# A change to a kernel

A Trainium2 kernel in Tile. Each change is traced through the code before it is run; then its result is given, and at the end why.

## The inputs

From the reference program:

~~~python
D_MODEL = 4096
BATCH = 1
SEQ = 256
DEPTH = 1
CHUNK = 64
Q_BLOCK = 128
MIX_WIDTH = D_MODEL
FOX_WIDTH = D_MODEL // 4
SSD_WIDTH = 3 * D_MODEL // 8
GDN_WIDTH = MIX_WIDTH - FOX_WIDTH - SSD_WIDTH
FOX_HEAD_DIM = 128
FOX_HEADS = FOX_WIDTH // FOX_HEAD_DIM
SSD_HEAD_DIM = 64
SSD_HEADS = SSD_WIDTH // SSD_HEAD_DIM
SSD_GROUPS = 4
SSD_HEADS_PER_GROUP = SSD_HEADS // SSD_GROUPS
SSD_STATE = 128
SSD_CONV_DIM = SSD_WIDTH + 2 * SSD_GROUPS * SSD_STATE
GDN_HEAD_DIM = 128
GDN_HEADS = GDN_WIDTH // GDN_HEAD_DIM
CONV_WIDTH = 4
EPS = 1e-6
IN_SIZES = (
    3 * FOX_WIDTH,
    FOX_HEADS,
    FOX_WIDTH,
    SSD_CONV_DIM,
    SSD_WIDTH,
    SSD_HEADS,
    3 * GDN_WIDTH,
    GDN_WIDTH,
    GDN_HEADS,
    GDN_HEADS,
)
IN_WIDTH = sum(IN_SIZES)
IN_SPLIT_POINTS = tuple(int(v) for v in np.cumsum(IN_SIZES)[:-1])
kernel_name = "hybrid_fox_ssd_gdn_parallel_heads"
_first_inputs = setup_inputs
_narrow_inputs = setup_inputs
~~~

The reference program's inputs, by name, type and shape:

~~~text
x: float32 [1, 256, 4096]
norm_w: float32 [1, 4096]
w_in: float32 [1, 4096, 14392]
w_out: float32 [1, 4096, 4096]
fox_b_f: float32 [1, 8]
fox_q_norm_w: float32 [1, 128]
fox_k_norm_w: float32 [1, 128]
fox_out_norm_w: float32 [1, 128]
ssd_conv_w: float32 [1, 4, 2560]
ssd_conv_b: float32 [1, 2560]
ssd_dt_bias: float32 [1, 24]
ssd_A_log: float32 [1, 24]
ssd_D: float32 [1, 24]
ssd_norm_w: float32 [1, 1536]
gdn_conv_w: float32 [1, 4, 4608]
gdn_dt_bias: float32 [1, 12]
gdn_A_log: float32 [1, 12]
gdn_norm_w: float32 [1, 128]
~~~

## The kernel

This version passes the check below.

~~~python
from contextlib import ExitStack
import numpy as np
import concourse.bass as bass
import concourse.tile as tile
from concourse import mybir
from concourse._compat import with_exitstack
F32 = mybir.dt.float32
F32R = mybir.dt.float32r
F16 = mybir.dt.float16
BF16 = mybir.dt.bfloat16
I32 = mybir.dt.int32
AF = mybir.ActivationFunctionType
ALU = mybir.AluOpType
AX = mybir.AxisListType
P = 128
D = 4096
T = 256
KT = 32
CK = 2
EPS = 1e-6
BIG = -1.0e30
HG = 4
FOX0, FOXF, FOXZ = 0, 3072, 3080
XS, BM, CM, SZ, SDT = 4104, 5640, 6152, 6664, 8200
GQ, GK, GV, GZ, GB, GA = 8224, 9760, 11296, 12832, 14368, 14380
NDT, NGA, NFF, NBE = 24, 12, 8, 12
NSP = NDT + NGA + NFF
NG = NSP + NBE
GATES = [(SDT, NDT), (GA, NGA), (FOXF, NFF), (GB, NBE)]
UNITS = []
for _g in range(3):
    for _n, _o in (("gq", GQ), ("gk", GK), ("gv", GV), ("gz", GZ)):
        UNITS.append((f"{_n}{_g}", _o + 512 * _g))
UNITS += [("sB", BM), ("sC", CM)]
UNITS += [(f"sx{_u}", XS + 512 * _u) for _u in range(3)]
UNITS += [(f"sz{_u}", SZ + 512 * _u) for _u in range(3)]
for _g in range(2):
    for _n, _o in (("fq", 0), ("fk", 1024), ("fv", 2048)):
        UNITS.append((f"{_n}{_g}", FOX0 + _o + 512 * _g))
UNITS += [(f"fz{_g}", FOXZ + 512 * _g) for _g in range(2)]
INW = NG + 512 * len(UNITS)
CUTS = [498] * 4 + [496] * 25
assert sum(CUTS) == INW == 14392
C_NW = 0
C_GCW = C_NW + KT
C_SCW = C_GCW + 36 * 4
C_SCB = C_SCW + 20 * 4
C_GN = C_SCB + 20
C_FQ = C_GN + 1
C_FK = C_FQ + 1
C_FO = C_FK + 1
C_SN = C_FO + 1
C_BIAS = C_SN + 12
C_ALOG = C_BIAS + NSP
C_SD = C_ALOG + NDT + NGA
NPRM = C_SD + NDT
M_ID, M_U, M_SL, M_SU = 0, 128, 256, 384
NCST = 512
LEVELS = (1, 2, 4, 8, 16, 32, 64)
def _consts():
    i = np.arange(P)
    ident = np.eye(P, dtype=np.float32)
    u = (i[:, None] <= i[None, :]).astype(np.float32)
    sl = (i[:, None] > i[None, :]).astype(np.float32)
    su = (i[:, None] < i[None, :]).astype(np.float32)
    cst = np.concatenate([ident, u, sl, su], axis=1)
    lev = np.zeros((P, len(LEVELS), P), np.float16)
    for n, b in enumerate(LEVELS):
        same = (i[:, None] // (2 * b)) == (i[None, :] // (2 * b))
        lev[:, n] = same & ((i[:, None] // b) % 2 == 0) & ((i[None, :] // b) % 2 == 1)
    return cst, lev
@with_exitstack
def tile_hybrid(ctx: ExitStack, tc: tile.TileContext, x, xT, w, wo, prm, cst, lev, out):
    nc = tc.nc
    cp = ctx.enter_context(tc.tile_pool(name="const", bufs=1))
    wp = ctx.enter_context(tc.tile_pool(name="wstream", bufs=3))
    hp = ctx.enter_context(tc.tile_pool(name="heads", bufs=1))
    sp = ctx.enter_context(tc.tile_pool(name="small", bufs=4))
    pp = ctx.enter_context(tc.tile_pool(name="psproj", bufs=3, space=bass.MemoryType.PSUM))
    ph = ctx.enter_context(tc.tile_pool(name="pshead", bufs=5, space=bass.MemoryType.PSUM))
    def r4(shape, dt=F32, name="r4"):
        return hp.tile(shape, dt, tag="r4", name=name, bufs=8)
    def t2(shape, dt=F32, name="t2"):
        return hp.tile(shape, dt, tag="t2", name=name, bufs=10)
    def h1(shape, name="h1"):
        return hp.tile(shape, F16, tag="h1", name=name, bufs=8)
    def small(n, name="sm", bufs=4):
        return sp.tile([P, n], F32, tag=f"{name}", name=name, bufs=bufs)
    def bank(name="bank"):
        return ph.tile([P, 512], F32, tag="bank", name=name)
    def v4(ap, n=4):
        return ap.rearrange("p (h c) -> p h c", h=n)
    def bc(ap, n):
        return ap.unsqueeze(2).broadcast_to([P, ap.shape[1], n])
    def mid(ap, n):
        return ap.unsqueeze(1).broadcast_to([P, n, ap.shape[1]])
    prm_s = cp.tile([P, NPRM], F32, name="prm_s")
    nc.scalar.dma_start(out=prm_s, in_=prm)
    cst_s = cp.tile([P, NCST], F32, name="cst_s")
    nc.scalar.dma_start(out=cst_s, in_=cst)
    lev_s = cp.tile([P, len(LEVELS), P], F16, name="lev_s")
    nc.scalar.dma_start(out=lev_s, in_=lev)
    ident = cst_s[:, M_ID:M_ID + P]
    U = cst_s[:, M_U:M_U + P]
    SL = cst_s[:, M_SL:M_SL + P]
    SU = cst_s[:, M_SU:M_SU + P]
    xh = [None] * KT
    xl = [None] * KT
    def load_x(j0):
        xr = r4([P, 4, T], name="xr")
        nc.scalar.dma_start(out=xr, in_=xT.rearrange("(p j) t -> p j t", p=P)[:, j0:j0 + 4, :])
        for jj in range(4):
            j = j0 + jj
            sc = prm_s[:, C_NW + j:C_NW + j + 1]
            h = cp.tile([P, T], F32R, tag=f"xh{j}", name=f"xh{j}")
            lo = cp.tile([P, T], F32R, tag=f"xl{j}", name=f"xl{j}")
            nc.scalar.activation(h, xr[:, jj, :], AF.Copy, scale=sc)
            nc.vector.scalar_tensor_tensor(out=lo, in0=xr[:, jj, :], scalar=sc, in1=h.bitcast(F32),
                                           op0=ALU.mult, op1=ALU.subtract)
            xh[j], xl[j] = h, lo
    def panel(src, n, before=None, lhs=None):
        ps = [pp.tile([P, 512], F32, tag="proj", name="proj") for _ in range(2)]
        for c in range(0, KT, CK):
            if before is not None:
                before(c)
            wr = wp.tile([P, CK, 512], F32, tag="wr", name="wr", bufs=3)
            nc.sync.dma_start(out=wr[:, :, :n], in_=src[:, c:c + CK, :])
            for j in range(CK):
                k = c + j
                wh = wp.tile([P, 512], F32R, tag="wh", name="wh")
                wl = wp.tile([P, 512], F32R, tag="wl", name="wl")
                nc.scalar.copy(wh[:, :n], wr[:, j, :n])
                nc.vector.tensor_tensor(out=wl[:, :n], in0=wr[:, j, :n], in1=wh[:, :n].bitcast(F32),
                                        op=ALU.subtract)
                a, b = (xh[k], xl[k]) if lhs is None else lhs(k)
                for tb in range(2):
                    ts = slice(tb * P, tb * P + P)
                    nc.tensor.matmul(ps[tb][:, :n], a[:, ts], wh[:, :n], start=k == 0, stop=False)
                    nc.tensor.matmul(ps[tb][:, :n], b[:, ts], wh[:, :n], start=False, stop=False)
                    nc.tensor.matmul(ps[tb][:, :n], a[:, ts], wl[:, :n], start=False, stop=k == KT - 1)
        return ps
    def rsqrt(v, n, name, bufs=2):
        y = small(n, f"{name}_y", bufs)
        t = small(n, f"{name}_t", bufs)
        nc.vector.tensor_scalar(out=t.bitcast(I32), in0=v.bitcast(I32), scalar1=1, scalar2=None,
                                op0=ALU.arith_shift_right)
        nc.vector.tensor_scalar(out=y.bitcast(I32), in0=t.bitcast(I32), scalar1=-1.0, scalar2=1597463007.0,
                                op0=ALU.mult, op1=ALU.add)
        for _ in range(3):
            nc.vector.tensor_tensor(out=t, in0=y, in1=y, op=ALU.mult)
            nc.vector.tensor_tensor(out=t, in0=t, in1=v, op=ALU.mult)
            nc.vector.tensor_scalar(out=t, in0=t, scalar1=-0.5, scalar2=1.5, op0=ALU.mult, op1=ALU.add)
            nc.vector.tensor_tensor(out=y, in0=y, in1=t, op=ALU.mult)
        return y
    def affine(dst, src, mul, add):
        nc.vector.tensor_scalar(out=dst, in0=src, scalar1=mul, scalar2=add, op0=ALU.mult, op1=ALU.add)
    st = {}
    def input_norm():
        part = cp.tile([P, 8], F32, name="part")
        for tb in range(2):
            for q in range(4):
                xt = r4([P, 1024], name="xt")
                nc.sync.dma_start(out=xt, in_=x[tb * P:tb * P + P, q * 1024:(q + 1) * 1024])
                sq = r4([P, 1024], name="xsq")
                nc.scalar.activation(sq, xt, AF.Square, accum_out=part[:, tb * 4 + q:tb * 4 + q + 1])
        ss = cp.tile([P, 2], F32, name="ss")
        nc.vector.tensor_reduce(out=ss, in_=v4(part, 2), op=ALU.add, axis=AX.X)
        affine(ss, ss, 1.0 / D, EPS)
        st["rstd"] = rsqrt(ss, 2, "xn", 1)
    def const_tiles():
        idb = cp.tile([P, P], BF16, name="idb")
        nc.vector.tensor_copy(idb, ident)
        idh = cp.tile([P, P], F16, name="idh")
        nc.vector.tensor_copy(idh, ident)
        mneg = cp.tile([P, P], BF16, name="mneg")
        nc.vector.tensor_scalar_mul(mneg, SL, BIG)
        slr = cp.tile([P, 2 * P], F32R, name="slr")
        nc.vector.tensor_scalar(out=slr[:, 0:P], in0=SL, scalar1=0.0, scalar2=1.0, op0=ALU.mult, op1=ALU.add)
        nc.vector.tensor_copy(slr[:, P:2 * P], SL)
        st.update(idb=idb, idh=idh, mneg=mneg, slr=slr)
    raw = {}
    def gates():
        gr = raw["gates"]
        pre = cp.tile([P, 2, NSP], F32, name="pre")
        nc.vector.tensor_tensor(out=pre, in0=gr[:, :, 0:NSP], in1=mid(prm_s[:, C_BIAS:C_BIAS + NSP], 2), op=ALU.add)
        f0 = NDT + NGA
        nc.vector.tensor_scalar_mul(pre[:, :, f0:NSP], pre[:, :, f0:NSP], -1.0)
        pf = pre.rearrange("p a b -> p (a b)")
        n = 2 * NSP
        ab = small(n, "g_ab", 1)
        nc.vector.scalar_tensor_tensor(out=ab, in0=pf, scalar=-1.0, in1=pf, op0=ALU.mult, op1=ALU.max)
        e = small(n, "g_e", 1)
        nc.scalar.activation(e, ab, AF.Exp, scale=-1.0)
        be = cp.tile([P, 2, NBE], F32, name="be")
        nc.scalar.activation(be, gr[:, :, NSP:NG], AF.Exp, scale=-1.0)
        ea = cp.tile([P, NSP], F32, name="ea")
        nc.vector.memset(ea[:, f0:NSP], -1.0)
        nc.scalar.activation(ea[:, 0:f0], prm_s[:, C_ALOG:C_ALOG + f0], AF.Exp)
        nc.vector.tensor_scalar_mul(ea[:, 0:f0], ea[:, 0:f0], -1.0)
        u = small(n, "g_u", 1)
        nc.vector.tensor_scalar_add(u, e, 1.0)
        res = small(n, "g_r", 1)
        nc.vector.scalar_tensor_tensor(out=res, in0=u, scalar=-1.0, in1=e, op0=ALU.add, op1=ALU.subtract)
        ru = small(n, "g_ru", 1)
        nc.vector.reciprocal(ru, u)
        nc.vector.tensor_tensor(out=res, in0=res, in1=ru, op=ALU.mult)
        lu = small(n, "g_lu", 1)
        nc.scalar.activation(lu, u, AF.Ln)
        nc.vector.tensor_tensor(out=lu, in0=lu, in1=res, op=ALU.subtract)
        spl = cp.tile([P, 2, NSP], F32, name="spl")
        nc.vector.scalar_tensor_tensor(out=spl.rearrange("p a b -> p (a b)"), in0=pf, scalar=0.0, in1=lu,
                                       op0=ALU.max, op1=ALU.add)
        ga = cp.tile([P, 2, NSP], F32, name="ga")
        nc.vector.tensor_tensor(out=ga, in0=spl, in1=mid(ea, 2), op=ALU.mult)
        gh = cp.tile([P, 2, NSP], F32R, name="gh")
        nc.vector.tensor_copy(gh, ga)
        gl = cp.tile([P, 2, NSP], F32R, name="gl")
        nc.vector.tensor_tensor(out=gl, in0=ga, in1=gh.bitcast(F32), op=ALU.subtract)
        nc.vector.tensor_scalar_add(be, be, 1.0)
        nc.vector.reciprocal(be, be)
        nbe = cp.tile([P, 2, NBE], F32, name="nbe")
        nc.vector.tensor_scalar_mul(nbe, be, -1.0)
        ps = bank("gps")
        nc.tensor.matmul(ps[:, 0:f0], U, ga[:, 1, 0:f0], start=True, stop=True)
        nc.tensor.matmul(ps[:, f0:2 * f0], SL, ga[:, 0, 0:f0], start=True, stop=True)
        dec = cp.tile([P, 2, f0], F32, name="dec")
        nc.scalar.activation(dec.rearrange("p a b -> p (a b)"), ps[:, 0:2 * f0], AF.Exp)
        st.update(spl=spl, ga=ga, gh=gh, gl=gl, be=be, nbe=nbe, gam=dec[:, 0, :], tail=dec[:, 1, :])
    def decay(tb, c0, n):
        g = [None, None]
        for i, src in enumerate((st["gh"], st["gl"])):
            g[i] = hp.tile([P, n, P], F32R, tag=f"G{i}", name=f"G{i}", bufs=1)
            nc.gpsimd.tensor_tensor(out=g[i], in0=mid(U, n), in1=bc(src[:, tb, c0:c0 + n].bitcast(F32), P),
                                    op=ALU.mult)
        ps = bank("dps")
        o = ps[:, 0:n * P]
        nc.tensor.matmul(o, st["slr"][:, P:2 * P], g[0].rearrange("p a b -> p (a b)"), start=True, stop=False)
        nc.tensor.matmul(o, st["slr"][:, P:2 * P], g[1].rearrange("p a b -> p (a b)"), start=False, stop=False)
        nc.tensor.matmul(o, st["idb"], mid(st["mneg"], n), start=False, stop=True)
        dt = t2([P, n, P], name="dmat")
        nc.scalar.activation(dt.rearrange("p a b -> p (a b)"), o, AF.Exp)
        return dt
    def conv_unit(src, cw, dst, bias=None):
        acc = r4([P, 4, T], name="acc")
        for pr in range(2):
            ps = bank("cps")
            for i in range(2):
                ct = 2 * pr + i
                for tb in range(2):
                    nc.tensor.transpose(ps[:, i * T + tb * P:i * T + tb * P + P],
                                        src[:, tb, ct * P:ct * P + P], ident)
            for i in range(2):
                ct = 2 * pr + i
                q = ps[:, i * T:(i + 1) * T]
                wc = [prm_s[:, cw + ct * 4 + j:cw + ct * 4 + j + 1] for j in range(4)]
                b = 0.0 if bias is None else prm_s[:, bias + ct:bias + ct + 1]
                nc.scalar.activation(acc[:, ct, :], q, AF.Identity, scale=wc[3], bias=b)
                for j in (2, 1, 0):
                    s = 3 - j
                    nc.vector.scalar_tensor_tensor(out=acc[:, ct, s:], in0=q[:, 0:T - s], scalar=wc[j],
                                                   in1=acc[:, ct, s:], op0=ALU.mult, op1=ALU.add)
        if dst is None:
            dst = acc
        nc.scalar.activation(dst, acc, AF.Silu)
        return dst
    def sumsq(dst, src):
        n, c = src.shape[1], src.shape[2]
        sq = t2([P, n, c], name="sq")
        nc.scalar.activation(sq, src, AF.Square)
        nc.vector.tensor_reduce(out=dst, in_=sq, op=ALU.add, axis=AX.X)
    mix = [None] * KT
    def to_mix(src, kt0, ncol, step=0):
        n = src[0].shape[1]
        for i0 in range(0, n, 2):
            m = min(2, n - i0)
            ps = bank("mps")
            for i in range(m):
                for tb in range(2):
                    nc.tensor.transpose(ps[:, i * T + tb * P:i * T + tb * P + P], src[tb][:, i0 + i, :], ident)
            for i in range(m):
                kt = kt0 + i0 + i
                if kt < 24:
                    mt = cp.tile([P, T], F32, name=f"mix{kt}")
                else:
                    if kt % 4 == 0:
                        st["fmix"] = hp.tile([P, 4, T], F32, tag="xtok", name=f"fmix{kt}", bufs=3)
                    mt = st["fmix"][:, kt % 4, :]
                c = ncol + step * (i0 + i)
                nc.scalar.activation(mt, ps[:, i * T:(i + 1) * T], AF.Copy, scale=prm_s[:, c:c + 1])
                mix[kt] = mt
    def gated_norm(ot, c, z):
        for tb in range(2):
            for h in range(HG):
                nc.vector.scalar_tensor_tensor(out=ot[tb][:, h, :], in0=ot[tb][:, h, :],
                                               scalar=c[:, tb * HG + h:tb * HG + h + 1],
                                               in1=z[:, tb, h * P:h * P + P], op0=ALU.mult, op1=ALU.mult)
    gd = {}
    def gdn_qkv(name, g):
        src = raw.pop(f"{name}{g}")
        cw = C_GCW + 4 * ({"gq": 0, "gk": 12, "gv": 24}[name] + 4 * g)
        if name == "gq":
            kq = [r4([P, HG, 2, P], name=f"kq{tb}") for tb in range(2)]
            acc = conv_unit(src, cw, None)
            for tb in range(2):
                nc.gpsimd.tensor_copy(kq[tb][:, :, 1, :], acc[:, :, tb * P:tb * P + P])
            ss = small(16, "ssqk", 2)
            for tb in range(2):
                ps = bank("qps")
                for h in range(HG):
                    nc.tensor.transpose(ps[:, h * P:h * P + P], kq[tb][:, h, 1, :], ident)
                sumsq(ss[:, 8 + 4 * tb:12 + 4 * tb], v4(ps))
            gd.update(kq=kq, ss=ss)
        elif name == "gk":
            kc = conv_unit(src, cw, None)
            ss = gd["ss"]
            kp = []
            for tb in range(2):
                ps = bank("kps")
                for h in range(HG):
                    nc.tensor.transpose(ps[:, h * P:h * P + P], kc[:, h, tb * P:tb * P + P], ident)
                sumsq(ss[:, 4 * tb:4 * tb + 4], v4(ps))
                kp.append(ps)
            nc.vector.tensor_scalar_add(ss, ss, EPS)
            rs = rsqrt(ss, 16, "rsqk")
            for tb in range(2):
                kn = t2([P, HG, P], name="kn")
                nc.vector.tensor_tensor(out=kn, in0=v4(kp[tb]), in1=bc(rs[:, 4 * tb:4 * tb + 4], P), op=ALU.mult)
                ps = bank("knps")
                for h in range(HG):
                    nc.tensor.transpose(ps[:, h * P:h * P + P], kn[:, h, :], ident)
                nc.scalar.copy(gd["kq"][tb][:, :, 0, :], v4(ps))
                if tb == 0:
                    kt = t2([P, HG, P], name="ktail")
                    c0 = NDT + HG * g
                    nc.gpsimd.tensor_tensor(out=kt, in0=kn, in1=bc(st["tail"][:, c0:c0 + HG], P), op=ALU.mult)
                    gd["ktail"] = kt
            gd["rs"] = rs
        else:
            vc = conv_unit(src, cw, None)
            vt = []
            for tb in range(2):
                ps = bank("vps")
                for h in range(HG):
                    nc.tensor.transpose(ps[:, h * P:h * P + P], vc[:, h, tb * P:tb * P + P], ident)
                v = t2([P, HG, P], name="vt")
                nc.scalar.copy(v, v4(ps))
                vt.append(v)
            gd["vt"] = vt
            gdn_core(g)
    def gdn_solve(tb, g):
        kq = gd["kq"][tb]
        dm = decay(tb, NDT + HG * g, HG)
        ds = t2([P, HG, P], name="ds")
        nc.gpsimd.tensor_tensor(out=ds, in0=dm, in1=mid(SU, HG), op=ALU.mult)
        qk = t2([P, HG, P], name="qk")
        m32 = t2([P, HG, P], name="m32")
        for pr in range(2):
            ps = bank("kkps")
            pv = ps.rearrange("p (h a c) -> p h a c", h=2, a=2)
            for i in range(2):
                h = 2 * pr + i
                nc.tensor.matmul(ps[:, i * T:(i + 1) * T], kq[:, h, 0, :], kq[:, h, :, :], start=True, stop=True)
            hs = slice(2 * pr, 2 * pr + 2)
            nc.vector.tensor_tensor(out=qk[:, hs, :], in0=pv[:, :, 1, :], in1=dm[:, hs, :], op=ALU.mult)
            for i in range(2):
                h = 2 * pr + i
                nc.vector.scalar_tensor_tensor(out=m32[:, h, :], in0=pv[:, i, 0, :],
                                               scalar=st["be"][:, tb, HG * g + h:HG * g + h + 1],
                                               in1=ds[:, h, :], op0=ALU.mult, op1=ALU.mult)
        m16 = h1([P, HG, P], name="m16")
        nc.scalar.copy(m16, m32)
        idh = st["idh"]
        tn = tt = None
        for n, b in enumerate(LEVELS):
            last = n == len(LEVELS) - 1
            mb = h1([P, HG, P], name="mb")
            nc.vector.tensor_tensor(out=mb, in0=m16, in1=mid(lev_s[:, n, :], HG), op=ALU.mult)
            if n == 0:
                ps = bank("aps")
                for h in range(HG):
                    nc.tensor.matmul(ps[:, h * P:h * P + P], mb[:, h, :], idh, start=True, stop=True)
                tn, tt = h1([P, HG, P], name="tn"), h1([P, HG, P], name="tt")
                nc.vector.tensor_tensor(out=tn, in0=mid(ident, HG), in1=v4(ps), op=ALU.subtract)
                nc.vector.tensor_tensor(out=tt, in0=mid(idh, HG), in1=mb, op=ALU.subtract)
                continue
            yp = bank("yps")
            for h in range(HG):
                nc.tensor.matmul(yp[:, h * P:h * P + P], mb[:, h, :], tn[:, h, :], start=True, stop=True)
            y = h1([P, HG, P], name="y")
            nc.scalar.copy(y, v4(yp))
            zp, zq = bank("zps"), bank("zqs")
            for h in range(HG):
                nc.tensor.matmul(zp[:, h * P:h * P + P], tt[:, h, :], y[:, h, :], start=True, stop=True)
                nc.tensor.matmul(zq[:, h * P:h * P + P], y[:, h, :], tt[:, h, :], start=True, stop=True)
            if last:
                tn2, tt2 = t2([P, HG, P], name="tn32"), t2([P, HG, P], name="tt32")
            else:
                tn2, tt2 = h1([P, HG, P], name="tn"), h1([P, HG, P], name="tt")
            nc.vector.tensor_tensor(out=tn2, in0=tn, in1=v4(zp), op=ALU.subtract)
            nc.vector.tensor_tensor(out=tt2, in0=tt, in1=v4(zq), op=ALU.subtract)
            tn, tt = tn2, tt2
        ap = bank("atps")
        for h in range(HG):
            nc.tensor.matmul(ap[:, h * P:h * P + P], m32[:, h, :], tn[:, h, :], start=True, stop=True)
        r = t2([P, HG, P], name="res")
        nc.gpsimd.tensor_tensor(out=r, in0=mid(ident, HG), in1=tn, op=ALU.subtract)
        nc.vector.tensor_tensor(out=r, in0=r, in1=v4(ap), op=ALU.subtract)
        r16 = h1([P, HG, P], name="r16")
        nc.scalar.copy(r16, r)
        cps = bank("cor")
        for h in range(HG):
            nc.tensor.matmul(cps[:, h * P:h * P + P], r[:, h, :], tt[:, h, :], start=True, stop=True)
        v16 = h1([P, HG, P], name="v16")
        nc.scalar.copy(v16, v4(cps))
        tf = t2([P, HG, P], name="tf")
        nc.vector.tensor_tensor(out=tf, in0=tt, in1=v4(cps), op=ALU.add)
        c2 = bank("cor2")
        for h in range(HG):
            nc.tensor.matmul(c2[:, h * P:h * P + P], r16[:, h, :], v16[:, h, :], start=True, stop=True)
        nc.vector.tensor_tensor(out=tf, in0=tf, in1=v4(c2), op=ALU.add)
        return qk, tf
    def mm4(name, lhs, rhs):
        ps = bank(name)
        for h in range(HG):
            nc.tensor.matmul(ps[:, h * P:h * P + P], lhs(h), rhs(h), start=True, stop=True)
        return ps
    def gdn_core(g):
        kq, vt, kt = gd["kq"], gd["vt"], gd["ktail"]
        hs = slice(HG * g, HG * g + HG)
        gam = st["gam"][:, NDT + HG * g:NDT + HG * g + HG]
        qk, tf = gdn_solve(0, g)
        ps = mm4("vn0", lambda h: tf[:, h, :], lambda h: vt[0][:, h, :])
        vn = t2([P, HG, P], name="vn")
        nc.vector.tensor_tensor(out=vn, in0=v4(ps), in1=bc(st["be"][:, 0, hs], P), op=ALU.mult)
        ps = mm4("s1", lambda h: kt[:, h, :], lambda h: vn[:, h, :])
        s1 = t2([P, HG, P], name="s1")
        nc.scalar.copy(s1, v4(ps))
        ps = mm4("o0", lambda h: qk[:, h, :], lambda h: vn[:, h, :])
        ot = [hp.tile([P, HG, P], F32, tag="ot", name=f"ot{tb}", bufs=2) for tb in range(2)]
        nc.scalar.copy(ot[0], v4(ps))
        qk, tf = gdn_solve(1, g)
        ps = mm4("ks", lambda h: kq[1][:, h, 0, :], lambda h: s1[:, h, :])
        nb = t2([P, HG, P], name="nb")
        for h in range(HG):
            nc.vector.scalar_tensor_tensor(out=nb[:, h, :], in0=ps[:, h * P:h * P + P], scalar=gam[:, h:h + 1],
                                           in1=vt[1][:, h, :], op0=ALU.mult, op1=ALU.subtract)
        ps = mm4("vn1", lambda h: tf[:, h, :], lambda h: nb[:, h, :])
        vn = t2([P, HG, P], name="vn")
        nc.vector.tensor_tensor(out=vn, in0=v4(ps), in1=bc(st["nbe"][:, 1, hs], P), op=ALU.mult)
        ps = mm4("qs", lambda h: kq[1][:, h, 1, :], lambda h: s1[:, h, :])
        qs = t2([P, HG, P], name="qs")
        nc.vector.tensor_tensor(out=qs, in0=v4(ps), in1=bc(gam, P), op=ALU.mult)
        ps = mm4("o1", lambda h: qk[:, h, :], lambda h: vn[:, h, :])
        nc.vector.tensor_tensor(out=ot[1], in0=qs, in1=v4(ps), op=ALU.add)
        so = small(8, "so", 2)
        for tb in range(2):
            sumsq(so[:, 4 * tb:4 * tb + 4], ot[tb])
        sq = small(8, "sqn", 2)
        nc.vector.tensor_scalar_mul(sq, gd["rs"][:, 8:16], float(P) ** -0.5)
        nc.vector.tensor_tensor(out=so, in0=so, in1=sq, op=ALU.mult)
        nc.vector.tensor_tensor(out=so, in0=so, in1=sq, op=ALU.mult)
        affine(so, so, 1.0 / P, EPS)
        c = rsqrt(so, 8, "rso")
        nc.vector.tensor_tensor(out=c, in0=c, in1=sq, op=ALU.mult)
        gd.update(ot=ot, c=c)
    def gdn_out(g):
        z = raw.pop(f"gz{g}")
        nc.scalar.activation(z, z, AF.Silu)
        gated_norm(gd["ot"], gd["c"], z)
        to_mix(gd["ot"], 4 * g, C_GN)
    sd = {}
    def ssd_bc(name):
        src = raw.pop(name)
        i = {"sB": 12, "sC": 16}[name]
        sd[name] = conv_unit(src, C_SCW + 4 * i, None, C_SCB + i)
        if name == "sB":
            ps = bank("btps")
            for g in range(4):
                nc.tensor.transpose(ps[:, g * P:g * P + P], sd["sB"][:, g, 0:P], ident)
            bt = t2([P, 4, P], name="btok")
            nc.scalar.copy(bt, v4(ps))
            sd["btok"] = bt
        else:
            cb = []
            for tb in range(2):
                ts = slice(tb * P, tb * P + P)
                ps = bank("cbps")
                for g in range(4):
                    nc.tensor.matmul(ps[:, g * P:g * P + P], sd["sB"][:, g, ts], sd["sC"][:, g, ts],
                                     start=True, stop=True)
                c = t2([P, 4, P], name="cb")
                nc.scalar.copy(c, v4(ps))
                cb.append(c)
            sd["cb"] = cb
            sd["xt"] = [hp.tile([P, 2, 512], F32, tag="xtok", name=f"xtok{u}", bufs=3) for u in range(3)]
    def ssd_x(u):
        src = raw.pop(f"sx{u}")
        xc = conv_unit(src, C_SCW + 16 * u, None, C_SCB + 4 * u)
        for tb in range(2):
            ps = bank("xtps")
            for i in range(4):
                nc.tensor.transpose(ps[:, i * P:i * P + P], xc[:, i, tb * P:tb * P + P], ident)
            nc.scalar.copy(sd["xt"][u][:, tb, :], ps)
        done = {0: (0,), 1: (1,), 2: (2, 3)}[u]
        for g in done:
            ssd_group(g)
    def pieces(g):
        a, o = 6 * g, 0
        while a < 6 * g + 6:
            n = min(6 * g + 6, (a // 8 + 1) * 8) - a
            yield a // 8, a % 8, n, o
            a, o = a + n, o + n
    def ssd_group(g):
        hh = slice(6 * g, 6 * g + 6)
        y_off = None
        for tb in range(2):
            xd = t2([P, 6, 64], name="xd")
            for u, a, n, o in pieces(g):
                xv = sd["xt"][u][:, tb, a * 64:(a + n) * 64].rearrange("p (h c) -> p h c", h=n)
                h0 = 6 * g + o
                nc.gpsimd.tensor_tensor(out=xd[:, o:o + n, :], in0=xv, in1=bc(st["spl"][:, tb, h0:h0 + n], 64),
                                        op=ALU.mult)
                nc.gpsimd.tensor_tensor(out=xv, in0=xv, in1=bc(prm_s[:, C_SD + h0:C_SD + h0 + n], 64), op=ALU.mult)
            m = [t2([P, 3, P], name="ms") for _ in range(2)]
            for i in range(2):
                dm = decay(tb, 6 * g + 3 * i, 3)
                nc.vector.tensor_tensor(out=m[i], in0=dm, in1=mid(sd["cb"][tb][:, g, :], 3), op=ALU.mult)
            yp = bank("yp")
            for h in range(6):
                nc.tensor.matmul(yp[:, h * 64:h * 64 + 64], m[h // 3][:, h % 3, :], xd[:, h, :], start=True, stop=True)
            yv = yp[:, 0:384].rearrange("p (h c) -> p h c", h=6)
            for u, a, n, o in pieces(g):
                xv = sd["xt"][u][:, tb, a * 64:(a + n) * 64].rearrange("p (h c) -> p h c", h=n)
                nc.vector.tensor_tensor(out=xv, in0=xv, in1=yv[:, o:o + n, :], op=ALU.add)
                if tb == 1:
                    nc.gpsimd.tensor_tensor(out=xv, in0=xv, in1=y_off[:, o:o + n, :], op=ALU.add)
            if tb == 0:
                nc.gpsimd.tensor_tensor(out=xd, in0=xd, in1=bc(st["tail"][:, hh], 64), op=ALU.mult)
                ps = bank("stps")
                nc.tensor.matmul(ps[:, 0:384], sd["btok"][:, g, :], xd.rearrange("p h c -> p (h c)"),
                                 start=True, stop=True)
                s = t2([P, 384], name="sst")
                nc.scalar.copy(s, ps[:, 0:384])
                ps = bank("yops")
                nc.tensor.matmul(ps[:, 0:384], sd["sC"][:, g, P:T], s, start=True, stop=True)
                y_off = t2([P, 6, 64], name="yoff")
                nc.vector.tensor_tensor(out=y_off, in0=ps[:, 0:384].rearrange("p (h c) -> p h c", h=6),
                                        in1=bc(st["gam"][:, hh], 64), op=ALU.mult)
    def ssd_z(u):
        z = raw.pop(f"sz{u}")
        nc.scalar.activation(z, z, AF.Silu)
        nc.gpsimd.tensor_tensor(out=sd["xt"][u], in0=sd["xt"][u], in1=z, op=ALU.mult)
        done = {0: (0,), 1: (1,), 2: (2, 3)}[u]
        for g in done:
            ssd_out(g)
    def ssd_out(g):
        ss = small(4, "ssy", 2)
        nc.vector.memset(ss, 0.0)
        for tb in range(2):
            for i, (u, a, n, o) in enumerate(pieces(g)):
                sq = t2([P, 384], name="ysq")
                nc.scalar.activation(sq[:, 0:n * 64], sd["xt"][u][:, tb, a * 64:(a + n) * 64], AF.Square,
                                     accum_out=ss[:, 2 * tb + i:2 * tb + i + 1])
        s2 = small(2, "ssy2", 2)
        nc.vector.tensor_reduce(out=s2, in_=v4(ss, 2), op=ALU.add, axis=AX.X)
        affine(s2, s2, 1.0 / 384, EPS)
        c = rsqrt(s2, 2, "rsy")
        yo = []
        for tb in range(2):
            y = t2([P, 3, P], name="yn")
            yf = y.rearrange("p a b -> p (a b)")
            for u, a, n, o in pieces(g):
                nc.vector.tensor_scalar_mul(yf[:, o * 64:(o + n) * 64], sd["xt"][u][:, tb, a * 64:(a + n) * 64],
                                            c[:, tb:tb + 1])
            yo.append(y)
        to_mix(yo, 12 + 3 * g, C_SN + 3 * g, 1)
    fx = {}
    def fox_qk(name, g):
        src = raw.pop(f"{name}{g}")
        sv = src.rearrange("p t (h c) -> p (t h) c", h=HG)
        sq = r4([P, 8, P], name="fsq")
        nc.scalar.activation(sq, sv, AF.Square)
        ss = small(8, "fss", 2)
        nc.vector.tensor_reduce(out=ss, in_=sq, op=ALU.add, axis=AX.X)
        affine(ss, ss, 1.0 / P, EPS)
        c = rsqrt(ss, 8, "frs")
        if name == "fq":
            nc.vector.tensor_scalar_mul(c, c, float(P) ** -0.5)
        nc.gpsimd.tensor_tensor(out=sv, in0=sv, in1=bc(c, P), op=ALU.mult)
        dst = r4([P, HG, T], name=f"{name}T")
        col = {"fq": C_FQ, "fk": C_FK}[name]
        for pr in range(2):
            ps = bank("fps")
            for i in range(2):
                h = 2 * pr + i
                for tb in range(2):
                    nc.tensor.transpose(ps[:, i * T + tb * P:i * T + tb * P + P], src[:, tb, h * P:h * P + P], ident)
            nc.scalar.activation(dst[:, 2 * pr:2 * pr + 2, :], v4(ps, 2), AF.Copy, scale=prm_s[:, col:col + 1])
        fx[name] = dst
    def fox_core(g):
        qT, kT, v = fx["fq"], fx["fk"], raw.pop(f"fv{g}")
        op = [bank("ofp") for _ in range(2)]
        slr, idb = st["slr"], st["idb"]
        for h in range(HG):
            col = NDT + NGA + HG * g + h
            gc = st["ga"]
            g0 = t2([P, P], name="g0")
            nc.gpsimd.tensor_tensor(out=g0, in0=U, in1=gc[:, 0, col:col + 1].broadcast_to([P, P]), op=ALU.mult)
            ga = t2([P, P], name="gall")
            nc.gpsimd.tensor_copy(ga, gc[:, 0, col:col + 1].broadcast_to([P, P]))
            g1 = []
            for i, src in enumerate((st["gh"], st["gl"])):
                t = hp.tile([P, P], F32R, tag=f"G{i}", name=f"fG{i}", bufs=1)
                nc.gpsimd.tensor_tensor(out=t, in0=U, in1=src[:, 1, col:col + 1].bitcast(F32).broadcast_to([P, P]),
                                        op=ALU.mult)
                g1.append(t)
            lp = bank("lgp")
            a = lp[:, 0:P]
            nc.tensor.matmul(a, qT[:, h, 0:P], kT[:, h, 0:P], start=True, stop=False)
            nc.tensor.matmul(a, g0, SL, start=False, stop=False)
            nc.tensor.matmul(a, st["mneg"], idb, start=False, stop=True)
            b = lp[:, P:3 * P]
            nc.tensor.matmul(b, qT[:, h, P:T], kT[:, h, :], start=True, stop=False)
            nc.tensor.matmul(b, g1[0], slr, start=False, stop=False)
            nc.tensor.matmul(b, g1[1], slr, start=False, stop=False)
            nc.tensor.matmul(lp[:, P:2 * P], ga, SL, start=False, stop=False)
            nc.tensor.matmul(lp[:, 2 * P:3 * P], st["mneg"], idb, start=False, stop=True)
            mx = small(2, "fmx", 2)
            nc.vector.reduce_max(out=mx[:, 0:1], in_=a, axis=AX.X)
            nc.vector.reduce_max(out=mx[:, 1:2], in_=b, axis=AX.X)
            nc.vector.tensor_scalar_mul(mx, mx, -1.0)
            pe = t2([P, 3 * P], name="pe")
            sm = small(2, "fsm", 2)
            nc.scalar.activation(pe[:, 0:P], a, AF.Exp, bias=mx[:, 0:1], accum_out=sm[:, 0:1])
            nc.scalar.activation(pe[:, P:3 * P], b, AF.Exp, bias=mx[:, 1:2], accum_out=sm[:, 1:2])
            nc.vector.reciprocal(sm, sm)
            nc.vector.tensor_scalar_mul(pe[:, 0:P], pe[:, 0:P], sm[:, 0:1])
            nc.vector.tensor_scalar_mul(pe[:, P:3 * P], pe[:, P:3 * P], sm[:, 1:2])
            tp = bank("ptp")
            for i in range(3):
                nc.tensor.transpose(tp[:, i * P:i * P + P], pe[:, i * P:i * P + P], ident)
            pt = t2([P, 3 * P], name="pt")
            nc.scalar.copy(pt, tp[:, 0:3 * P])
            cs = slice(h * P, h * P + P)
            nc.tensor.matmul(op[0][:, cs], pt[:, 0:P], v[:, 0, cs], start=True, stop=True)
            nc.tensor.matmul(op[1][:, cs], pt[:, P:2 * P], v[:, 0, cs], start=True, stop=False)
            nc.tensor.matmul(op[1][:, cs], pt[:, 2 * P:3 * P], v[:, 1, cs], start=False, stop=True)
        ot = [hp.tile([P, HG, P], F32, tag="ot", name=f"fot{tb}", bufs=2) for tb in range(2)]
        so = small(8, "so", 2)
        for tb in range(2):
            nc.scalar.copy(ot[tb], v4(op[tb]))
            sumsq(so[:, 4 * tb:4 * tb + 4], ot[tb])
        affine(so, so, 1.0 / P, EPS)
        fx[f"c{g}"] = rsqrt(so, 8, f"rfo{g}")
        fx[f"ot{g}"] = ot
    def fox_out(g):
        z = raw.pop(f"fz{g}")
        nc.scalar.activation(z, z, AF.Silu)
        gated_norm(fx[f"ot{g}"], fx[f"c{g}"], z)
        to_mix(fx[f"ot{g}"], 24 + 4 * g, C_FO)
    def unit_done(name):
        k, i = name[:2], name[2:]
        if name == "gates":
            gates()
        elif k in ("gq", "gk", "gv"):
            gdn_qkv(k, int(i))
        elif k == "gz":
            gdn_out(int(i))
        elif name in ("sB", "sC"):
            ssd_bc(name)
        elif k == "sx":
            ssd_x(int(i))
        elif k == "sz":
            ssd_z(int(i))
        elif k in ("fq", "fk"):
            fox_qk(k, int(i))
        elif k == "fv":
            fox_core(int(i))
        else:
            fox_out(int(i))
    spans, o = [("gates", 0, NG)], NG
    for name, _ in UNITS:
        spans.append((name, o, 512))
        o += 512
    def first(c):
        if c % 4 == 0:
            load_x(c)
    off = 0
    for i, n in enumerate(CUTS):
        src = w[off * D:(off + n) * D].rearrange("(p j n) -> p j n", p=P, n=n)
        ps = panel(src, n, first if i == 0 else None)
        if i == 0:
            const_tiles()
            input_norm()
        done = []
        for name, u0, uw in spans:
            lo, hi = max(u0, off), min(u0 + uw, off + n)
            if lo >= hi:
                continue
            if name not in raw:
                if name == "gates":
                    raw[name] = cp.tile([P, 2, NG], F32, name="graw")
                else:
                    raw[name] = r4([P, 2, 512], name=f"raw_{name}")
            for tb in range(2):
                nc.scalar.activation(raw[name][:, tb, lo - u0:hi - u0], ps[tb][:, lo - off:hi - off], AF.Copy,
                                     scale=st["rstd"][:, tb:tb + 1])
            if hi == u0 + uw:
                done.append(name)
        for name in done:
            unit_done(name)
        off += n
    ml = {}
    def mix_split(k):
        if k not in ml:
            h = cp.tile([P, T], F32R, tag=f"xh{k}", name=f"mh{k}")
            lo = cp.tile([P, T], F32R, tag=f"xl{k}", name=f"ml{k}")
            nc.scalar.copy(h, mix[k])
            nc.vector.tensor_tensor(out=lo, in0=mix[k], in1=h.bitcast(F32), op=ALU.subtract)
            ml[k] = (h, lo)
        return ml[k]
    for i in range(8):
        cs = slice(i * 512, (i + 1) * 512)
        ps = panel(wo[i].rearrange("p (j n) -> p j n", n=512), 512, lhs=mix_split)
        for tb in range(2):
            ts = slice(tb * P, tb * P + P)
            xr = t2([P, 512], name="xres")
            nc.scalar.dma_start(out=xr, in_=x[ts, cs])
            nc.vector.tensor_tensor(out=xr, in0=xr, in1=ps[tb], op=ALU.add)
            nc.scalar.dma_start(out=out[ts, cs], in_=xr)
def _layout(x, norm_w, w_in, w_out, fox_b_f, fox_q_norm_w, fox_k_norm_w, fox_out_norm_w, ssd_conv_w, ssd_conv_b,
            ssd_dt_bias, ssd_A_log, ssd_D, ssd_norm_w, gdn_conv_w, gdn_dt_bias, gdn_A_log, gdn_norm_w):
    a = lambda v: np.asarray(v)[0]
    x2 = a(x)
    w = a(w_in)
    cols = np.concatenate([np.arange(o, o + n) for o, n in GATES] + [np.arange(o, o + 512) for _, o in UNITS])
    parts, off = [], 0
    for n in CUTS:
        parts.append(np.take(w, cols[off:off + n], axis=1).reshape(-1))
        off += n
    wf = np.concatenate(parts)
    rows = np.concatenate([np.arange(2560, 4096), np.arange(1024, 2560), np.arange(0, 1024)])
    wo = a(w_out)[rows].reshape(KT, P, 8, 512).transpose(2, 1, 0, 3).reshape(8, P, KT * 512)
    col = lambda v, n: np.asarray(v).reshape(n, P).T
    row = lambda v: np.broadcast_to(np.asarray(v).reshape(1, -1), (P, np.asarray(v).size))
    taps = lambda v, n: np.asarray(v).reshape(4, n, P).transpose(2, 1, 0).reshape(P, 4 * n)
    prm = np.concatenate([
        a(norm_w).reshape(P, KT),
        taps(a(gdn_conv_w), 36),
        taps(a(ssd_conv_w), 20),
        col(a(ssd_conv_b), 20),
        col(a(gdn_norm_w), 1), col(a(fox_q_norm_w), 1), col(a(fox_k_norm_w), 1), col(a(fox_out_norm_w), 1),
        col(a(ssd_norm_w), 12),
        row(a(ssd_dt_bias)), row(a(gdn_dt_bias)), row(a(fox_b_f)),
        row(a(ssd_A_log)), row(a(gdn_A_log)),
        row(a(ssd_D)),
    ], axis=1)
    cst, lev = _consts()
    c = np.ascontiguousarray
    return {"x": c(x2), "xT": c(x2.T), "w": c(wf), "wo": c(wo), "prm": c(prm), "cst": c(cst), "lev": c(lev)}
def _trace(nc, arrays):
    args = {n: nc.dram_tensor(f"in_{n}", v.shape, mybir.dt.from_np(v.dtype), kind="ExternalInput").ap()
            for n, v in arrays.items()}
    args["out"] = nc.dram_tensor("out_0", (T, D), F32, kind="ExternalOutput").ap()
    with tile.TileContext(nc) as tc:
        tile_hybrid(tc, **args)
def kernel(**inputs):
    import concourse.bacc as bacc
    from concourse.bass_utils import run_bass_kernel_spmd
    arrays = _layout(**inputs)
    nc = bacc.Bacc("TRN2", target_bir_lowering=False, num_devices=1)
    _trace(nc, arrays)
    r = run_bass_kernel_spmd(nc, [{f"in_{n}": v for n, v in arrays.items()}], core_ids=[0])
    return r.results[0]["out_0"].reshape(1, T, D)
~~~

## The check

Each version is built for the chip and then run in the instruction-level simulator with its race detector on. The run must end, and the outputs must be finite and agree with the reference within bounds. A version can fail by a data race, a semaphore race, a deadlock, NaN or inf, wrong values, a read of memory that it has not written, or a refusal by the build. The simulator fills memory that was never written with NaN and refuses most reads of bytes that still belong to an earlier tile. Tile gives a tile its slot at its first write; tiles of one tag take their slots in the order in which the code first writes them, while other ready work may be reordered; a deadlock over slots is found when the kernel is built.

## Change 1, to the kernel above

~~~diff
--- before.py
+++ after.py
@@ -78,10 +78,11 @@
     sp = ctx.enter_context(tc.tile_pool(name="small", bufs=4))
     pp = ctx.enter_context(tc.tile_pool(name="psproj", bufs=3, space=bass.MemoryType.PSUM))
     ph = ctx.enter_context(tc.tile_pool(name="pshead", bufs=5, space=bass.MemoryType.PSUM))
-    def r4(shape, dt=F32, name="r4"):
-        return hp.tile(shape, dt, tag="r4", name=name, bufs=8)
-    def t2(shape, dt=F32, name="t2"):
-        return hp.tile(shape, dt, tag="t2", name=name, bufs=10)
+    BUFS = {"raw": 3, "acc": 2, "keep": 5, "t2": 8, "vt": 2, "kt": 1, "qk": 2, "ot": 2}
+    def r4(shape, dt=F32, name="r4", tag="acc"):
+        return hp.tile(shape, dt, tag=tag, name=name, bufs=BUFS[tag])
+    def t2(shape, dt=F32, name="t2", tag="t2"):
+        return hp.tile(shape, dt, tag=tag, name=name, bufs=BUFS[tag])
     def h1(shape, name="h1"):
         return hp.tile(shape, F16, tag="h1", name=name, bufs=8)
     def small(n, name="sm", bufs=4):
@@ -283,7 +284,7 @@
                     mt = cp.tile([P, T], F32, name=f"mix{kt}")
                 else:
                     if kt % 4 == 0:
-                        st["fmix"] = hp.tile([P, 4, T], F32, tag="xtok", name=f"fmix{kt}", bufs=3)
+                        st["fmix"] = r4([P, 4, T], name=f"fmix{kt}", tag="keep")
                     mt = st["fmix"][:, kt % 4, :]
                 c = ncol + step * (i0 + i)
                 nc.scalar.activation(mt, ps[:, i * T:(i + 1) * T], AF.Copy, scale=prm_s[:, c:c + 1])
@@ -299,7 +300,7 @@
         src = raw.pop(f"{name}{g}")
         cw = C_GCW + 4 * ({"gq": 0, "gk": 12, "gv": 24}[name] + 4 * g)
         if name == "gq":
-            kq = [r4([P, HG, 2, P], name=f"kq{tb}") for tb in range(2)]
+            kq = [r4([P, HG, 2, P], name=f"kq{tb}", tag="keep") for tb in range(2)]
             acc = conv_unit(src, cw, None)
             for tb in range(2):
                 nc.gpsimd.tensor_copy(kq[tb][:, :, 1, :], acc[:, :, tb * P:tb * P + P])
@@ -330,7 +331,7 @@
                     nc.tensor.transpose(ps[:, h * P:h * P + P], kn[:, h, :], ident)
                 nc.scalar.copy(gd["kq"][tb][:, :, 0, :], v4(ps))
                 if tb == 0:
-                    kt = t2([P, HG, P], name="ktail")
+                    kt = t2([P, HG, P], name="ktail", tag="kt")
                     c0 = NDT + HG * g
                     nc.gpsimd.tensor_tensor(out=kt, in0=kn, in1=bc(st["tail"][:, c0:c0 + HG], P), op=ALU.mult)
                     gd["ktail"] = kt
@@ -342,7 +343,7 @@
                 ps = bank("vps")
                 for h in range(HG):
                     nc.tensor.transpose(ps[:, h * P:h * P + P], vc[:, h, tb * P:tb * P + P], ident)
-                v = t2([P, HG, P], name="vt")
+                v = t2([P, HG, P], name="vt", tag="vt")
                 nc.scalar.copy(v, v4(ps))
                 vt.append(v)
             gd["vt"] = vt
@@ -352,7 +353,7 @@
         dm = decay(tb, NDT + HG * g, HG)
         ds = t2([P, HG, P], name="ds")
         nc.gpsimd.tensor_tensor(out=ds, in0=dm, in1=mid(SU, HG), op=ALU.mult)
-        qk = t2([P, HG, P], name="qk")
+        qk = t2([P, HG, P], name="qk", tag="qk")
         m32 = t2([P, HG, P], name="m32")
         for pr in range(2):
             ps = bank("kkps")
@@ -436,7 +437,7 @@
         s1 = t2([P, HG, P], name="s1")
         nc.scalar.copy(s1, v4(ps))
         ps = mm4("o0", lambda h: qk[:, h, :], lambda h: vn[:, h, :])
-        ot = [hp.tile([P, HG, P], F32, tag="ot", name=f"ot{tb}", bufs=2) for tb in range(2)]
+        ot = [t2([P, HG, P], name=f"ot{tb}", tag="ot") for tb in range(2)]
         nc.scalar.copy(ot[0], v4(ps))
         qk, tf = gdn_solve(1, g)
         ps = mm4("ks", lambda h: kq[1][:, h, 0, :], lambda h: s1[:, h, :])
@@ -472,12 +473,12 @@
     def ssd_bc(name):
         src = raw.pop(name)
         i = {"sB": 12, "sC": 16}[name]
-        sd[name] = conv_unit(src, C_SCW + 4 * i, None, C_SCB + i)
+        sd[name] = conv_unit(src, C_SCW + 4 * i, r4([P, 4, T], name=name, tag="keep"), C_SCB + i)
         if name == "sB":
             ps = bank("btps")
             for g in range(4):
                 nc.tensor.transpose(ps[:, g * P:g * P + P], sd["sB"][:, g, 0:P], ident)
-            bt = t2([P, 4, P], name="btok")
+            bt = t2([P, 4, P], name="btok", tag="kt")
             nc.scalar.copy(bt, v4(ps))
             sd["btok"] = bt
         else:
@@ -488,11 +489,11 @@
                 for g in range(4):
                     nc.tensor.matmul(ps[:, g * P:g * P + P], sd["sB"][:, g, ts], sd["sC"][:, g, ts],
                                      start=True, stop=True)
-                c = t2([P, 4, P], name="cb")
+                c = t2([P, 4, P], name="cb", tag="vt")
                 nc.scalar.copy(c, v4(ps))
                 cb.append(c)
             sd["cb"] = cb
-            sd["xt"] = [hp.tile([P, 2, 512], F32, tag="xtok", name=f"xtok{u}", bufs=3) for u in range(3)]
+            sd["xt"] = [r4([P, 2, 512], name=f"xtok{u}", tag="keep") for u in range(3)]
     def ssd_x(u):
         src = raw.pop(f"sx{u}")
         xc = conv_unit(src, C_SCW + 16 * u, None, C_SCB + 4 * u)
@@ -587,7 +588,7 @@
         if name == "fq":
             nc.vector.tensor_scalar_mul(c, c, float(P) ** -0.5)
         nc.gpsimd.tensor_tensor(out=sv, in0=sv, in1=bc(c, P), op=ALU.mult)
-        dst = r4([P, HG, T], name=f"{name}T")
+        dst = r4([P, HG, T], name=f"{name}T", tag="keep")
         col = {"fq": C_FQ, "fk": C_FK}[name]
         for pr in range(2):
             ps = bank("fps")
@@ -645,7 +646,7 @@
             nc.tensor.matmul(op[0][:, cs], pt[:, 0:P], v[:, 0, cs], start=True, stop=True)
             nc.tensor.matmul(op[1][:, cs], pt[:, P:2 * P], v[:, 0, cs], start=True, stop=False)
             nc.tensor.matmul(op[1][:, cs], pt[:, 2 * P:3 * P], v[:, 1, cs], start=False, stop=True)
-        ot = [hp.tile([P, HG, P], F32, tag="ot", name=f"fot{tb}", bufs=2) for tb in range(2)]
+        ot = [t2([P, HG, P], name=f"fot{tb}", tag="ot") for tb in range(2)]
         so = small(8, "so", 2)
         for tb in range(2):
             nc.scalar.copy(ot[tb], v4(op[tb]))
@@ -701,7 +702,7 @@
                 if name == "gates":
                     raw[name] = cp.tile([P, 2, NG], F32, name="graw")
                 else:
-                    raw[name] = r4([P, 2, 512], name=f"raw_{name}")
+                    raw[name] = r4([P, 2, 512], name=f"raw_{name}", tag="raw")
             for tb in range(2):
                 nc.scalar.activation(raw[name][:, tb, lo - u0:hi - u0], ps[tb][:, lo - off:hi - off], AF.Copy,
                                      scale=st["rstd"][:, tb:tb + 1])
@@ -762,7 +763,7 @@
     args = {n: nc.dram_tensor(f"in_{n}", v.shape, mybir.dt.from_np(v.dtype), kind="ExternalInput").ap()
             for n, v in arrays.items()}
     args["out"] = nc.dram_tensor("out_0", (T, D), F32, kind="ExternalOutput").ap()
-    with tile.TileContext(nc) as tc:
+    with tile.TileContext(nc, schedule_with_timeline_sim=True) as tc:
         tile_hybrid(tc, **args)
 def kernel(**inputs):
     import concourse.bacc as bacc
~~~

### Trace

1. The hunks, in order.
 - `r4`/`t2` take a tag; slots come from `BUFS`: raw 3, acc 2, keep 5, t2 8, vt 2, kt 1, qk 2, ot 2. Formerly r4 had 8, t2 10, xtok 3, ot 2.
 - `fmix` moves from xtok to keep.
 - `kq` moves to keep.
 - `ktail` moves to kt.
 - `vt` moves to vt.
 - `qk` moves to qk.
 - gdn `ot` goes through `t2`, still tag ot with 2 slots.
 - `sB`/`sC` get an explicit keep `dst`; `btok` moves to kt.
 - `cb` moves to vt; `xtok` moves to keep.
 - `fqT`/`fkT` move to keep.
 - `fot` goes through `t2`, tag ot.
 - `raw_*` moves to raw.
 - `TileContext` gets `schedule_with_timeline_sim=True`.
 PSUM pools, shapes, indices and arithmetic stay. What is left in acc: `xr`, `xt`, `xsq`, `acc`, `fsq`.

2. Space, in bytes per partition. The heads pool had 8·4096 + 10·2048 + 3·4096 + 2·2048 = 69632 in these tags; now (3+2+5)·4096 + (8+2+1+2+2)·2048 = 40960 + 30720 = 71680. Growth is 2048, so the total is needed.
 - const: prm 396·4 = 1584, cst 2048, lev 1792, xh and xl 64·1024 = 65536, mix 24·1024 = 24576, the rest (part, ss, idb, idh, mneg, slr, pre, be, ea, spl, ga, gh, gl, nbe, dec, graw) 4696. Sum 100232.
 - wstream: 3·4096 + 3·2048 + 3·2048 = 24576.
 - heads: 71680 + h1 8192 + G0/G1 4096 = 83968.
 - small: gates 6·352 = 2112, the others 1216. Sum 3328.
 Total 212104. Rounding each slot up to 32 bytes adds about 376 (mostly the 8-byte statistics), giving 212480. The Trainium skill puts trn2's usable partition at about 208 KiB, that is 224 less a 16 KiB descriptor scratch: 212992. It fits by a few hundred bytes, on a limit stated as approximate. This stays a residual risk.

3. Tag raw, 3 slots. Cuts are 498 or 496, units 512, gates 56, so one cut touches at most two 512-wide units. First cut: gates (const pool) and `raw_gq0` columns 0 to 442. Second: the end of gq0 and the start of gk0, both written before `unit_done("gq0")`. Each unit is popped and read only in its own handler. Two are live at once, so three slots suffice.

4. Tag acc, 2 slots. In panel 0 eight `load_x` calls write `xr`; the third waits for the first, whose readers are the four activations and four vector instructions traced before it. `input_norm` alternates `xt` and `xsq`: two live, and the next `xt` needs only a finished Square. Can a conv hold two? `acc` lives to the `Silu`, or to the transposes or copies in the same handler: one. `fsq` ends at its reduce.

5. Tag keep, 5 slots. gdn: `kq0`, `kq1`, last read in `gdn_core(g)` ("ks", "qs"), before the next group's `gq`. Next `sB`, `sC`, then `xtok0..2`, which take slots only when `ssd_x(u)` copies into them. Even with `sB` kept, that is exactly 5; `sB` is last read in the `cbps` matmuls. `sC` ends in group 3 of `ssd_x(2)`, xtok ends in `ssd_z(2)`. Fox: `fqT`, `fkT` per group, then `fmix24` and `fmix28`. At most four at a time. It closes on lifetimes in code order.

6. Does `dst` for `sB` alter anything? `nc.scalar.activation(dst, acc, AF.Silu)` writes all of [P,4,T], the shape of `acc`, before the transposes read it under `sd["sB"]`.

7. Tags vt, kt, qk.
 - vt: `vt[0]`, `vt[1]` written at gv, last read by "vn0" and `nb` in the same core. `cb` takes both slots at sC and holds them through `ssd_x(2)`; nothing else follows in that tag.
 - kt: `ktail` is written at gk (tb 0 only) and read by "s1" at gv; the next comes at the next gk. `btok` comes after group 2.
 - qk: one per solve, read at "o0" and "o1"; the next group reuses two released slots.

8. Tag t2, 8 slots, in the longest stretch, `gdn_solve(1)`: `s1` held, then `dmat`, `ds`, `m32`; `dmat` and `ds` end before the level loop. At the end `s1`, `m32`, `tn32`, `tt32`, `res`: five, with `vn` of block 0 perhaps still draining: six. After that `s1`, `tf`, `nb`, `vn`, `qs`, fewer. ssd: `yoff`, `xd`, two `dmat`, two `ms`: six; tb 0 adds `sst`, then `yoff` after the matrices. fox: `g0`, `gall`, `pe`, `pt` per head. Eight covers each.

9. Tag ot, 2 slots: is there a cycle in fox? Units run fq0 fk0 fv0 fq1 fk1 fv1 fz0 fz1. `fox_core(1)` writes its `fot0` while the pair of group 0 is last read only later, in `fox_out(0)`. Four tiles, two slots: the write cannot go in code order. The passing code had the same two slots, so the question is whether the work that frees them needs anything the blocked part holds under the new tags.
 - `fox_out(0)` needs `raw_fz0` complete. Its tail comes from the panel after fv1, which also starts `raw_fz1`: raw holds fz0, fz1 and at most fv1, whose readers are matmuls into `op` before the blocked copy. Three slots, enough.
 - Its scale `c0` is under `rfo0_y`, apart from `rfo1_y`.
 - `gated_norm` is in place and takes no t2, so the blocked `sq` of `sumsq` is not ahead of it in a tag.
 - `to_mix` takes `mps` banks: `op` holds two of 5, the `lgp`/`ptp` banks are released. `fmix24` is the next keep tile, after `fkT1`, already written.
 - proj, `wr`, `wh`, `wl` do not depend on `fot`.
 So `fox_out(0)` is ready work that may be moved ahead of the blocked copy; once `mps` transposes have read `ot`, both slots free.

10. Does the new scheduling argument break an order? Its code is not printed. Dependencies come from tile accesses, and the accumulations sharing the `lgp` bank are unchanged. The Trainium skill warns that a second `first_mm` in a bank clears an open group's bits; `a` must therefore finish before `b` starts, and that rests on the same-bank TensorE order being kept, which the change does not alter in the printed code.

11. Engines and operands: all moved tiles remain SBUF F32 of the same shapes. No PSUM operand goes to GpSimd, and no read precedes its writer.

12. Weighed: no lifetime overflows a tag without ready work to free it. The riskiest place is the ot tag in fox, closed by the independent `raw_fz0`, `rfo0` and `fmix24`. Next come the few hundred spare bytes, and the unprinted scheduling mode. The forecast is that it builds, ends and agrees.

Verdict before the run: it passes the check (chance of passing: 77 in 100).

### Result

The version passed the check.

## Why change 1 passed

A near version deadlocked:

~~~text
DeadlockException: Deadlock detected!
Tile fot0_13258 (needed by I-13261, InstTensorCopy from kernel.py::651) is waiting for a slot of tag 'ot' of pool 'heads' (bufs=2); all of that tag's slots are held by fot0_11932, fot1_11933.
If the tiles on a line above must be live at the same time, raise bufs= for their tag or give some of them another tag.
  line 772, in kernel: _trace(nc, arrays)
  line 765, in _trace: with tile.TileContext(nc, linearize=True) as tc:
~~~

From that version to this one (the hunks that bear on the fault; 8 others are left out):

~~~diff
--- before.py
+++ after.py
@@ -79,8 +79,9 @@
     pp = ctx.enter_context(tc.tile_pool(name="psproj", bufs=3, space=bass.MemoryType.PSUM))
     ph = ctx.enter_context(tc.tile_pool(name="pshead", bufs=5, space=bass.MemoryType.PSUM))
-    def r4(shape, dt=F32, name="r4"):
-        return hp.tile(shape, dt, tag="r4", name=name, bufs=8)
-    def t2(shape, dt=F32, name="t2"):
-        return hp.tile(shape, dt, tag="t2", name=name, bufs=10)
+    BUFS = {"raw": 3, "acc": 2, "keep": 5, "t2": 8, "vt": 2, "kt": 1, "qk": 2, "ot": 2}
+    def r4(shape, dt=F32, name="r4", tag="acc"):
+        return hp.tile(shape, dt, tag=tag, name=name, bufs=BUFS[tag])
+    def t2(shape, dt=F32, name="t2", tag="t2"):
+        return hp.tile(shape, dt, tag=tag, name=name, bufs=BUFS[tag])
     def h1(shape, name="h1"):
         return hp.tile(shape, F16, tag="h1", name=name, bufs=8)
@@ -284,5 +285,5 @@
                 else:
                     if kt % 4 == 0:
-                        st["fmix"] = hp.tile([P, 4, T], F32, tag="xtok", name=f"fmix{kt}", bufs=3)
+                        st["fmix"] = r4([P, 4, T], name=f"fmix{kt}", tag="keep")
                     mt = st["fmix"][:, kt % 4, :]
                 c = ncol + step * (i0 + i)
@@ -646,5 +647,5 @@
             nc.tensor.matmul(op[1][:, cs], pt[:, P:2 * P], v[:, 0, cs], start=True, stop=False)
             nc.tensor.matmul(op[1][:, cs], pt[:, 2 * P:3 * P], v[:, 1, cs], start=False, stop=True)
-        ot = [hp.tile([P, HG, P], F32, tag="ot", name=f"fot{tb}", bufs=2) for tb in range(2)]
+        ot = [t2([P, HG, P], name=f"fot{tb}", tag="ot") for tb in range(2)]
         so = small(8, "so", 2)
         for tb in range(2):
@@ -702,5 +703,5 @@
                     raw[name] = cp.tile([P, 2, NG], F32, name="graw")
                 else:
-                    raw[name] = r4([P, 2, 512], name=f"raw_{name}")
+                    raw[name] = r4([P, 2, 512], name=f"raw_{name}", tag="raw")
             for tb in range(2):
                 nc.scalar.activation(raw[name][:, tb, lo - u0:hi - u0], ps[tb][:, lo - off:hi - off], AF.Copy,
@@ -763,5 +764,5 @@
             for n, v in arrays.items()}
     args["out"] = nc.dram_tensor("out_0", (T, D), F32, kind="ExternalOutput").ap()
-    with tile.TileContext(nc, linearize=True) as tc:
+    with tile.TileContext(nc, schedule_with_timeline_sim=True) as tc:
         tile_hybrid(tc, **args)
 def kernel(**inputs):
~~~

The place closest to breaking is tag `ot`: two slots, four fox tiles. `fox_core(0)` fills both slots, and only `fox_out(0)`, called when `fz0` ends, reads that pair last. Yet `fox_core(1)` writes its pair with `nc.scalar.copy(ot[tb], v4(op[tb]))` earlier in the code, so two slots cannot serve code order.

The near version has `linearize=True`, and its message shows this: fot0_13258 waits while fot0_11932 and fot1_11933 hold all of `ot`. The lines the diff removes match the passing kernel except for that argument. Its `ot` count, `bufs=2`, equals this version's `"ot": 2`. So the pool tags did not cure it. What keeps this version right is `schedule_with_timeline_sim=True` in place of `linearize=True`: with two slots and a build that ended, `fox_out(0)` must have been placed ahead of the blocked copy, as other ready work may be. The passing kernel was protected by a plain `tile.TileContext(nc)`.

The new tags leave that move possible: `fz0`, `fz1` and at most `fv1` fill the three `raw` slots, `rfo0` is separate from `rfo1`, and `fmix24` follows `fkT1` in `keep`.

The deciding rule is slot at first write, in code order within a tag, with other ready work free to move. It comes from the stated check; the message confirms the full tag. Linearizing with the new tags: not run.

On a chip. No chip run of this version is shown, and a pass in the simulator leaves that open.

The trace in hindsight. The forecast was right. Step 9 decided it: it found four tiles for two `ot` slots and named the independent work that frees them; the near message prints that full tag. Recounted: step 2's 212104 bytes plus 376 of rounding is 212480, a few hundred under the limit of about 208 KiB; step 5's five `keep` tiles fit exactly; the cut at index 27 (counting from 0) ends at 13896, past the end of `fz0` at 13880, so it also starts `fz1` as step 9 says. The result settles the doubt about space in step 2 and, for this checker, the unprinted scheduling mode of step 10, which step 9 also relied on without seeing it.

To carry over. When a change alters slot tags or the `TileContext` scheduling argument, find each tag that holds fewer slots than code order needs, and check that the work freeing them can run ahead of the blocked write and that the mode still allows reordering.
